# A change to a kernel

A Trainium2 kernel in raw Bass. Each change is traced through the code before it is run; then its result is given, and at the end why.

## The inputs

From the reference program:

~~~python
D_MODEL = 1024
BATCH = 1
SEQ = 512
DEPTH = 2
N_MIXERS = 2
RWKV_HEAD_SIZE = 64
RWKV_HEADS = D_MODEL // RWKV_HEAD_SIZE
DECAY_LORA = 64
AAA_LORA = 64
GATE_LORA = 160
GN_EPS = 64e-5
N_SHIFT_BRANCHES = 6
POOL_WINDOWS = (2, 4, 8, 16)
POOL_GROUPS = 4
POOL_GROUP_WIDTH = D_MODEL // POOL_GROUPS
PEER_HEADS = 8
N_KEYS = 128
N_EXPERTS = N_KEYS * N_KEYS
PEER_TOPK = 16
PEER_DK = 256
PEER_DK_HALF = PEER_DK // 2
PEER_BLOCK = 128
ALPHA = (2 * DEPTH) ** 0.25
BETA = (8 * DEPTH) ** -0.25
LN_EPS = 1e-5
N_MOD = 6
kernel_name = 'hybrid_rwkv7_pool_peer_deepnorm_adaln'
_drawn_inputs = setup_inputs
def setup_inputs(seed: int = 0) -> dict:
    key = jax.random.key(seed)
    ks = list(jax.random.split(key, 32))
    D = D_MODEL
    n_rwkv = (DEPTH + 1) // 2
    n_pool = DEPTH // 2
    H, N = RWKV_HEADS, RWKV_HEAD_SIZE
    return {
        'x': _normal(ks[0], (BATCH, SEQ, D), 1.0),
        'c': _normal(ks[1], (BATCH, D), 1.0),
        'ada_w': _normal(ks[2], (DEPTH, D, N_MOD * D), D ** -0.5),
        'ada_b': _normal(ks[3], (DEPTH, N_MOD * D), 0.02),
        'ln_g': 1.0 + _normal(ks[4], (DEPTH, 2, D), 0.05),
        'ln_b': _normal(ks[5], (DEPTH, 2, D), 0.02),
        'rw_mu': jax.random.uniform(ks[6], (n_rwkv, N_SHIFT_BRANCHES, D), jnp.float32),
        'rw_w_rkv': _normal(ks[7], (n_rwkv, 3, D, D), D ** -0.5),
        'rw_w0': jax.random.uniform(ks[8], (n_rwkv, D), jnp.float32, -6.0, -1.0),
        'rw_w1': _normal(ks[9], (n_rwkv, D, DECAY_LORA), 0.5 * D ** -0.5),
        'rw_w2': _normal(ks[10], (n_rwkv, DECAY_LORA, D), 0.5 * DECAY_LORA ** -0.5),
        'rw_a0': _normal(ks[11], (n_rwkv, D), 0.1),
        'rw_a1': _normal(ks[12], (n_rwkv, D, AAA_LORA), D ** -0.5),
        'rw_a2': _normal(ks[13], (n_rwkv, AAA_LORA, D), AAA_LORA ** -0.5),
        'rw_g1': _normal(ks[14], (n_rwkv, D, GATE_LORA), D ** -0.5),
        'rw_g2': _normal(ks[15], (n_rwkv, GATE_LORA, D), GATE_LORA ** -0.5),
        'rw_k_k': 0.85 + _normal(ks[16], (n_rwkv, D), 0.05),
        'rw_k_a': 1.0 + _normal(ks[17], (n_rwkv, D), 0.05),
        'rw_r_k': _normal(ks[18], (n_rwkv, H, N), 0.1),
        'rw_lnx_g': 1.0 + _normal(ks[19], (n_rwkv, D), 0.05),
        'rw_lnx_b': _normal(ks[20], (n_rwkv, D), 0.02),
        'rw_w_o': _normal(ks[21], (n_rwkv, D, D), BETA * D ** -0.5),
        'pl_w_in': _normal(ks[22], (n_pool, D, D), D ** -0.5),
        'pl_w_grp': _normal(ks[23], (n_pool, POOL_GROUPS, POOL_GROUP_WIDTH, POOL_GROUP_WIDTH), POOL_GROUP_WIDTH ** -0.5),
        'pl_scale': 1.0 + _normal(ks[24], (n_pool, D), 0.1),
        'pl_w_out': _normal(ks[25], (n_pool, D, D), BETA * D ** -0.5),
        'pe_w_q': _normal(ks[26], (DEPTH, D, PEER_HEADS * PEER_DK), D ** -0.5),
        'pe_keys': _normal(ks[27], (DEPTH, PEER_HEADS, 2, N_KEYS, PEER_DK_HALF), PEER_DK_HALF ** -0.5),
        'pe_u': _normal(ks[28], (DEPTH, N_EXPERTS, D), D ** -0.5),
        'pe_v': _normal(ks[29], (DEPTH, N_EXPERTS, D), BETA),
    }
def setup_inputs(seed=0):
    import zlib
    import numpy as np
    out = dict(_drawn_inputs(seed))
    spreads = {}
    factors = {'rw_w1': 2.95, 'rw_w2': 3.056, 'rw_a0': 3.197, 'rw_lnx_g': 3.126, 'rw_lnx_b': 4.54}
    for name, (base, spread) in spreads.items():
        noise = np.random.default_rng([zlib.crc32(name.encode()), seed]).standard_normal(out[name].shape)
        drawn = base * np.exp(spread * noise) if base else spread * noise
        out[name] = __import__('jax').numpy.asarray(drawn.astype(out[name].dtype))
    for name, factor in factors.items():
        out[name] = (out[name] * factor).astype(out[name].dtype)
    return out
~~~

## The kernel

This version passes the check below. Parts that the changes do not touch are left out, as marked.

~~~python
from contextlib import ExitStack
import concourse.bass as bass
from concourse import mybir
F32 = mybir.dt.float32
F32R = mybir.dt.float32r
U32 = mybir.dt.uint32
BF16 = mybir.dt.bfloat16
ALU = mybir.AluOpType
ACT = mybir.ActivationFunctionType
AX = mybir.AxisListType
P = 128
HEAD = 64
TOPK = 16
# ... lines 14 to 18 left out
N_MOD = 6
LOG_DECAY = -float(2.718281828459045 ** -0.5)
LOWEST = -3.0e38
class Chain:
    def __init__(self, eng, sem, per=0):
        self.eng, self.sem, self.per, self.base, self.n, self.turn = eng, sem, per, 0, 0, None
# ... lines 25 to 30 left out
    def wait(self):
        if self.turn is None:
            self.eng.wait_ge(self.sem, self.base + self.n)
        else:
            self.eng.wait_ge(self.sem, self.turn * self.per + (self.base + self.n))
    def enter(self, turn, first=0):
        self.base, self.n, self.turn = self.base + self.n - first * self.per, 0, turn
    def leave(self, turns):
        assert self.n == self.per, f"{self.n} signals in a turn, {self.per} said"
        self.base, self.n, self.turn = self.base + turns * self.per, 0, None
def hold(eng, spare):
    eng.sem_inc(spare, 1)
def signals(nc, ctx, prefix, made, last):
    def sem(name):
        made.append(nc.alloc_semaphore(prefix + name))
        return made[-1]
    def end():
        nc.clear_and_free_semaphores(made)
# ... lines 49 to 52 left out
class Arena:
    def __init__(self, nc, prefix, offset, end):
        self.nc, self.prefix, self.offset, self.end = nc, prefix, offset, end
    def __call__(self, name, shape, dtype=F32):
        size = 4
        for n in shape[1:]:
            size *= n
        t = self.nc.alloc_sbuf_tensor_at(f"{self.prefix}_{name}", shape, dtype, offset=self.offset)
        self.offset += (size + 31) // 32 * 32
        assert self.offset <= self.end, f"{self.prefix}_{name} ends at {self.offset} of {self.end}"
# ... lines 63 to 66 left out
BESIDE_PRODUCTS = DEPTH * N_MOD - FIRST_MODS
AT_COND, AT_BIAS = 88, 96
COLS = AT_BIAS + DEPTH * N_MOD * 8
SCAN_LEVELS = 5
HALF_P = P // 2
def scan_views(held):
    at, views = 0, {}
    for name, n in (("masks", 4 * P), ("sums", 2 * P), ("eye", HALF_P), ("pairs", HALF_P), ("levels", SCAN_LEVELS * HALF_P),
                    ("spread", 8 * P)):
        views[name] = held[:, at:at + n]
        at += n
    return views
def turn_x(pe, const, x_sb, banks, x_loaded, x_turned, h_made):
    TT, KT = x_sb.shape[1], x_sb.shape[2] // P
    for k in range(KT):
        if k >= 2:
            pe.wait_ge(h_made, k - 1)
        for t in range(TT):
            if k == 0 and x_loaded is not None:
# ... lines 86 to 99 stand in the diff
        KT, S = xT.shape[1], xT.shape[2]
        D = KT * P
        TT = S // P
        HALF = D // 2
        DL, AL, GL = p["w1"].shape[1], p["a1"].shape[1], p["g1"].shape[1]
        GR = GL - P
        NH = D // HEAD
        modT, ones = const["modT"], const["ones"]
        cols = const["cols"]
        cond, biasT, raw = const["cond"], cols[:, AT_BIAS:COLS], const["mod_raw"]
        hT = arena("hT", [P, KT, S + 1])
        xs = arena("xs", [P, 2, KT, S])
        OWN, MORE = KT, TT
        w_own = arena("w", [P, OWN, D])
        w = [w_own[:, n] for n in range(OWN)] + [rw["s"][:, n] for n in range(MORE)]
        tw, ta, tg = arena("tw", [DL + 1, S]), arena("ta", [P, S]), arena("tg", [P, 2, S])
        sq, sig, mu1 = arena("sq", [P, 2, S]), arena("sig", [P, KT]), arena("mu1", [P, 48])
        mod_acc, to_sum, bias1 = arena("mod_acc", [P, D]), arena("to_sum", [P, KT, NH]), arena("bias1", [P, 2 * KT])
        held = rw["held"]
# ... lines 119 to 137 left out
        ps = ctx.enter_context(nc.psum_tensor("rwp_ps", [P, 8, 512], F32))
# ... lines 139 to 141 left out
        x_loaded = [sem(f"x{k}_loaded") for k in range(KT)]
# ... lines 143 to 150 left out
        h_made, pad_made, row_made = sem("h_made"), sem("pad_made"), sem("row_made")
# ... lines 152 to 160 left out
        GA = TG + 2
        TA = GA + TT
        GB = TA + 1
# ... lines 164 to 174 left out
        def w_at(n, k):
            at = KT * n + k
# ... lines 177 to 179 left out
        def _(sp):
# ... lines 181 to 197 left out
            sp.dma_start(const["made"][:], const_in).then_inc(const_loaded, 16)
            for k in range(KT):
                if k + 1 < KT:
                    load_first(k + 1)
                sp.dma_start(hT[:, k, 1:S + 1], xT[:, k]).then_inc(x_loaded[k], 16)
# ... lines 203 to 225 left out
            sp.dma_start(held[:, 0:scan_in.shape[1]], scan_in).then_inc(held_loaded, 16)
# ... lines 227 to 241 left out
        def _(dve):
# ... lines 243 to 245 left out
            v.memset(hT[:, :, 0:1], 0.0).then_inc(pad_made, 1)
            dve.wait_ge(sig_made, 1)
            v.tensor_tensor(cond[:], cols[:, AT_COND:AT_BIAS], sig[:], ALU.mult).then_inc(cond_made, 1)
            v.tensor_scalar(mu1[:], cols[:, 0:48], -1.0, 1.0, ALU.mult, ALU.add).then_inc(mu1_made, 1)
# ... lines 250 to 256 left out
            def sum_first(k):
                acc = first_acc[k % 2]
# ... lines 259 to 261 left out
                for i in range(KT):
                    part = first_w[k % NF][:, :, i]
                    if i == 0:
                        v.tensor_scalar(acc, part, cond[:, 0:1], None, ALU.mult).then_inc(first_step, 1)
                    else:
                        dve.wait_ge(first_step, KT * k + i)
                        v.scalar_tensor_tensor(out=acc, in0=part, scalar=cond[:, i:i + 1], in1=acc, op0=ALU.mult,
                                               op1=ALU.add).then_inc(first_step, 1)
            def make_h(k):
# ... lines 271 to 273 left out
                v.tensor_tensor(shift_of[:, :, k:k + 1], raw_of[:, :, k:k + 1], bias_of[:, :, k:k + 1], ALU.add).then_inc(shifts_made, 1)
                dve.wait_ge(shifts_made, k + 1)
                dve.wait_ge(x_loaded[k], 16)
                v.tensor_scalar(hT[:, k, 1:S + 1], hT[:, k, 1:S + 1], modT[:, KT + k:KT + k + 1], modT[:, k:k + 1], ALU.mult,
                                ALU.add).then_inc(h_made, 1)
            def shift_part(i, n, k):
                dve.wait_ge(h_made, k + 1)
                v.tensor_scalar(xs[:, slot_of[n], k], hT[:, k, 0:S], cols[:, n * KT + k:n * KT + k + 1], None,
                                ALU.mult).then_inc(part_made, 1)
            def own_part(i, n, k):
                dve.wait_ge(part_made, i * KT + k + 1)
                v.scalar_tensor_tensor(out=xs[:, slot_of[n], k], in0=hT[:, k, 1:S + 1], scalar=mu1[:, n * KT + k:n * KT + k + 1],
                                       in1=xs[:, slot_of[n], k], op0=ALU.mult, op1=ALU.add).then_inc(xs_made, 1)
            def add_mod(n):
                k, acc = n % KT, mod_sum[n // KT % 2]
                slot, loaded = mod_at(n)
                dve.wait_ge(mod_loaded[slot], loaded)
                if k == 0:
                    if n >= 2 * KT:
                        dve.wait_ge(mod_summed, n // KT - 1)
                    v.tensor_scalar(acc, mod_w[slot], cond[:, 0:1], None, ALU.mult).then_inc(mod_used, 1)
                else:
                    dve.wait_ge(mod_used, n)
                    v.scalar_tensor_tensor(out=acc, in0=mod_w[slot], scalar=cond[:, k:k + 1], in1=acc, op0=ALU.mult,
                                           op1=ALU.add).then_inc(mod_used, 1)
# ... lines 299 to 328 left out
            v.tensor_tensor(raw[:], raw[:], biasT, ALU.add).then_inc(raw_made, 1)
# ... lines 330 to 338 left out
            v.tensor_copy(raw_rows, mod_bank[0:modT.shape[1], 0:P]).then_inc(rows_made, 1)
        @block.tensor
        def _(pe):
# ... lines 342 to 368 left out
            def term(n, k, m):
                at, _ = w_at(n, k)
# ... lines 371 to 375 left out
            def step(n, k):
                at, loaded = w_at(n, k)
                pe.wait_ge(w_loaded[at], loaded)
# ... lines 379 to 444 left out
            def gates(half):
                cs, at = slice(half * HALF, (half + 1) * HALF), (GA, GB)[half]
# ... lines 447 to 460 left out
            for m in range(KT):
                if m == 0:
# ... lines 463 to 466 left out
                    pe.transpose(mod_bank[:, 0:rows_in], mod_row, const["ident"][0:rows_in, 0:rows_in]).then_inc(mod_turned, 1)
                if m == KT // 2:
                    pe.wait_ge(raw_made, 1)
                    pe.transpose(mod_bank[0:modT.shape[1], 0:P], raw[:], const["ident"][:]).then_inc(raw_turned, 1)
# ... lines 471 to 473 left out
        def _(act):
            def take(n, out, func, width=P, bias=0.0):
                act.wait_ge(product_done, n + 1)
                nc.scalar.activation(out, ring[n % RING][0:width, :], func, bias=bias).then_inc(evacuated, 1)
# ... lines 478 to 496 left out
            for m in range(KT):
# ... lines 498 to 502 left out
                nc.scalar.activation(sq[:, m % 2], ring[(K0 + m) % RING], ACT.Square,
                                     scale=cols[:, 64 + m:65 + m]).then_inc(sq_made, 1)
# ... lines 505 to 515 left out
            nc.scalar.activation(rw["n16"][:], rw["n16"][:], ACT.Sqrt).then_inc(norm_root, 1)
# ... lines 517 to 532 left out
def phase_rwkv_scan(nc, made, const, arena, rw, p, D, S, w_o, w_out):
    with ExitStack() as ctx:
        sem = signals(nc, ctx, "scan_", made, True)
        KT, TT = D // P, S // P
# ... lines 537 to 545 left out
        cols, ident = const["cols"], const["ident"]
# ... lines 547 to 577 left out
        G = [XY[0][:, 0], XY[0][:, 1], XY[1][:, 0], XY[1][:, 1], gB[:, 0], gB[:, 1], XY[1][:, 0], XY[1][:, 1]]
# ... lines 579 to 603 left out
        def finish_y(eng, ch, K):
# ... lines 605 to 611 left out
            eng.tensor_tensor(rw["g"][:, c, rd], rw["g"][:, c, rd], yc[:], ALU.mult).then_inc(y_finished, 1)
        @block.sync
        def _(sp):
# ... lines 615 to 619 left out
            for k in range(KT):
                sp.dma_start(w_o["raw"][:, k], w_out[k * P:(k + 1) * P, :]).then_inc(wo_loaded[k], 16)
        @block.gpsimd
        def _(pool):
# ... lines 624 to 659 left out
            for k in range(SPLIT_EARLY):
                pool.wait_ge(wo_rounded, k + 1)
                g.tensor_tensor(w_o["lo"][:, k], w_o["raw"][:, k], w_o["hi"][:, k].bitcast(F32), ALU.subtract).then_inc(wo_split, 1)
        @block.vector
        def _(dve):
# ... lines 665 to 716 left out
            def take_variance(K):
                dve.wait_ge(sq_made, K + 1)
                ch(v.tensor_reduce(st2[:], heads(ysq[:]), AX.X, ALU.add))
                v.tensor_scalar(st2[:], st2[:], 1.0 / HEAD, GN_EPS, ALU.mult, ALU.add).then_inc(var_made, 1)
# ... lines 721 to 769 left out
        def _(act):
            a = nc.scalar
            def decays(K, b):
# ... lines 773 to 783 left out
                a.activation(fac[:, K // 2 % 2, of], cumB[:, ms, 0, P - 1], ACT.Exp, scale=LOG_DECAY).then_inc(exps_made, 1)
# ... lines 785 to 793 left out
            def round_wo(k):
                act.wait_ge(wo_loaded[k], 16)
                a.activation(w_o["hi"][:, k], w_o["raw"][:, k], ACT.Copy).then_inc(wo_rounded, 1)
# ... lines 797 to 1051 left out
def load_norm_rows(sp, kept, layer, which, mod_rows, ln_g, ln_b, loaded):
    D = ln_g.shape[0]
    g0 = (layer * N_MOD + 3 * which + 2) * D
    for name, row in (("gate", mod_rows[g0:g0 + D]), ("g_row", ln_g), ("b_row", ln_b)):
        sp.dma_start(kept[name][:], row.partition_broadcast(P)).then_inc(loaded, 16)
def norm_tiles(arena, sem, D, tiles):
    nt = dict(square=arena("square", [P, D]), eps=arena("eps", [P, 1]))
    nt.update({n: arena(n, [P, tiles]) for n in ("total", "mean", "sumsq", "dev")})
    nt.update({n: sem(n) for n in ("mean_made", "sq_made", "dev_made", "normed")})
    return nt
def norm_sum(nc, ch, nt, i, t, x, gate):
    v, D = nc.vector, nt["square"].shape[1]
    if i == 0:
        ch(v.memset(nt["eps"][:], LN_EPS))
    total = nt["total"][:, i:i + 1]
    ch(v.tensor_tensor(t, t, gate[:], ALU.mult))
    ch(v.scalar_tensor_tensor(out=t, in0=x, scalar=ALPHA, in1=t, op0=ALU.mult, op1=ALU.add, accum_out=total))
    v.tensor_scalar(nt["mean"][:, i:i + 1], total, -1.0 / D, None, ALU.mult).then_inc(nt["mean_made"], 1)
def norm_dev(nc, act, nt, i, t):
    a, D = nc.scalar, nt["square"].shape[1]
    mean, sumsq, dev = (nt[n][:, i:i + 1] for n in ("mean", "sumsq", "dev"))
    act.wait_ge(nt["mean_made"], i + 1)
    a.activation(nt["square"][:], t, ACT.Square, bias=mean, accum_out=sumsq).then_inc(nt["sq_made"], 1)
    act.wait_ge(nt["sq_made"], i + 1)
    a.activation(dev, sumsq, ACT.Sqrt, scale=1.0 / D, bias=nt["eps"][:]).then_inc(nt["dev_made"], 1)
def norm_out(nc, dve, ch, nt, i, t, x, g_row, b_row):
    v = nc.vector
    mean, dev = nt["mean"][:, i:i + 1], nt["dev"][:, i:i + 1]
    dve.wait_ge(nt["mean_made"], i + 1)
    dve.wait_ge(nt["dev_made"], i + 1)
    ch.send(v.reciprocal(dev, dev))
# ... lines 1083 to 1090 stand in the diff
        TT, D = xt.shape[1], xt.shape[2]
# ... lines 1092 to 1098 stand in the diff
        turned, yhi_made, ylo_made, wlo_made, y_done = sem("turned"), sem("yhi"), sem("ylo"), sem("wlo"), sem("y_done")
        block = ctx.enter_context(nc.Block())
        @block.sync
        def _(sp):
            sp.dma_start(xt[:], rows(x)).then_inc(x_loaded, 16)
            load_norm(sp, rows_loaded, kept)
# ... lines 1105 to 1109 left out
        def _(pe):
            def turn(k):
                if k >= 2:
                    pe.wait_ge(ylo_made, k - 1)
                for t in range(TT):
                    mm = pe.transpose(tb[k % 2][:, t * P:(t + 1) * P], y_rows[:, t, k * P:(k + 1) * P], const["ident"][:])
                mm.then_inc(turned, 1)
            def add(t, k):
# ... lines 1118 to 1127 left out
            for k in range(KT):
# ... lines 1129 to 1131 left out
                mm = add(0, k)
                if k + 2 < KT:
                    turn(k + 2)
            mm.then_inc(y_done, 1)
            for t in range(1, TT):
                if t >= 2:
                    pe.wait_ge(nt["normed"], t - 1)
# ... lines 1139 to 1151 stand in the diff
            ch = Chain(dve, sem("dve"))
            for k in range(KT):
                dve.wait_ge(yhi_made, k + 1)
                v.tensor_tensor(ylo[:, k], tb[k % 2], yhi[:, k].bitcast(F32), ALU.subtract).then_inc(ylo_made, 1)
            dve.wait_ge(x_loaded, 16)
            dve.wait_ge(rows_loaded, 48)
            for t in range(TT):
# ... lines 1159 to 1165 stand in the diff
        TT, D = xt.shape[1], xt.shape[2]
        KT, S = D // P, TT * P
        GROUPS = len(POOL_WINDOWS)
        TPG = KT // GROUPS
        PAD = 16
        FIRST = 4
        arena = Arena(nc, "pool", w_in["end"], arena.end)
        raw_at = arena.offset
        w, wlo = arena("w", [P, KT, D]), Arena(nc, "poollo", raw_at, arena.end)("w", [P, KT, D], F32R)
        whi = Arena(nc, "poolhi", base, arena.end)("w", [P, KT, D], F32R)
        wg = arena("wg", [P, GROUPS, TPG, TPG * P])
        h_at = arena.offset
        hT, lo = arena("hT", [P, KT, S]), Arena(nc, "poolhlo", h_at, arena.end)("lo", [P, KT, S], F32R)
        hi = arena("hi", [P, KT, S], F32R)
        zT = arena("zT", [P, KT, PAD + S])
        s_a, s_b = arena("s_a", [P, TPG, PAD + S]), arena("s_b", [P, TPG, PAD + S])
        first_inv = arena("first_inv", [P, GROUPS, PAD])
        scale_rows, scale = arena("scale_rows", [KT, P]), arena("scale", [P, KT])
        nt = norm_tiles(arena, sem, D, TT)
        ps = ctx.enter_context(nc.psum_tensor("pool_ps", [P, 8, 512], F32))
        ring, xb, cb = [ps[:, b] for b in range(KT)], [ps[:, 4], ps[:, 5]], ps[:, 6]
        yb = [ps[:, 0:2], ps[:, 2:4]]
        of_tile = [b.rearrange("p a q -> p (a q)") for b in yb]
        scale_loaded, wg_loaded, rows_loaded = sem("scale_loaded"), sem("wg_loaded"), sem("rows_loaded")
        w_loaded = [sem(f"w{k}_loaded") for k in range(KT)]
        scale_turned, scale_made, counted = sem("scale_turned"), sem("scale"), sem("counted")
        x_turned, h_made, hi_made, lo_made = sem("x_turned"), sem("h_made"), sem("hi"), sem("lo")
# ... lines 1193 to 1198 stand in the diff
            sp.dma_start(scale_rows[:], p["scale"].rearrange("(k p) -> k p", p=P)).then_inc(scale_loaded, 16)
            sp.dma_start(wg[:], p["w_grp"].rearrange("g (c p) e -> p g c e", p=P)).then_inc(wg_loaded, 16)
            for k in range(KT):
                sp.dma_start(w[:, k], p["w_out"][k * P:(k + 1) * P, :]).then_inc(w_loaded[k], 16)
            load_norm(sp, rows_loaded, kept)
        @block.gpsimd
        def _(pool):
            pool.wait_ge(lo_made, 2)
            for k in range(IN_EARLY, KT):
                nc.gpsimd.tensor_tensor(w_in["lo"][:, k], w_in["raw"][:, k], w_in["hi"][:, k].bitcast(F32),
                                        ALU.subtract).then_inc(inlo_made, 1)
            for g in range(GROUPS):
                nc.gpsimd.iota(first_inv[:, g], pattern=[[1, PAD]], base=1, channel_multiplier=0,
                               allow_small_or_imprecise_dtypes=True).then_inc(counted, 1)
        @block.tensor
        def _(pe):
            def turn(k):
                if k >= 2:
                    pe.wait_ge(h_made, k - 1)
                for t in range(TT):
                    mm = pe.transpose(xb[k % 2][:, t * P:(t + 1) * P], xt[:, t, k * P:(k + 1) * P], const["ident"][:])
                mm.then_inc(x_turned, 1)
# ... lines 1221 to 1240 left out
            pe.transpose(cb[:, 0:KT], scale_rows[:], const["ident"][0:KT, 0:KT]).then_inc(scale_turned, 1)
# ... lines 1242 to 1250 left out
            for m in range(KT):
# ... lines 1252 to 1254 left out
                for c in range(TPG):
                    mm = pe.matmul(ring[m], wg[:, g, c, (m % TPG) * P:(m % TPG + 1) * P], zT[:, g * TPG + c, PAD:PAD + S],
                                   start=(c == 0), stop=(c == TPG - 1))
                mm.then_inc(product_done, 1)
            for t in range(TT):
                if t >= 2:
                    pe.wait_ge(nt["normed"], t - 1)
                ts = slice(t * P, (t + 1) * P)
                for k in range(KT):
# ... lines 1264 to 1268 left out
                    for half in range(2):
                        ds = slice(half * 512, (half + 1) * 512)
                        for n, (a, b) in enumerate(((hi[:, k, ts], whi[:, k, ds]), (hi[:, k, ts], wlo[:, k, ds]),
                                                    (lo[:, k, ts], whi[:, k, ds]))):
# ... lines 1273 to 1278 stand in the diff
            for k in range(KT):
                act.wait_ge(h_made, k + 1)
                a.activation(hi[:, k], hT[:, k], ACT.Copy).then_inc(hi_made, 1)
            def take_z(m):
# ... lines 1283 to 1290 left out
            for m in range(FIRST, KT):
                take_z(m)
            act.wait_ge(w_loaded[KT - 1], 16)
            a.activation(whi[:, KT - 1], w[:, KT - 1], ACT.Copy).then_inc(whi_made, 1)
            act.wait_ge(scale_made, 1)
# ... lines 1296 to 1303 stand in the diff
            ch = Chain(dve, sem("dve"))
            ch.send(v.memset(zT[:, :, 0:PAD], 0.0))
            ch.send(v.memset(s_a[:, :, 0:PAD], 0.0))
            ch(v.memset(s_b[:, :, 0:PAD], 0.0))
            def make_h(k):
                dve.wait_ge(x_turned, k + 1)
                col = N_MOD * KT + k
                shift, by = const["modT"][:, col:col + 1], const["modT"][:, col + KT:col + KT + 1]
                v.tensor_scalar(hT[:, k], xb[k % 2], by, shift, ALU.mult, ALU.add).then_inc(h_made, 1)
            def split_h(k):
                dve.wait_ge(hi_made, k + 1)
                v.tensor_tensor(lo[:, k], hT[:, k], hi[:, k].bitcast(F32), ALU.subtract).then_inc(lo_made, 1)
# ... lines 1316 to 1323 left out
            v.tensor_copy(scale[:], cb[:, 0:KT]).then_inc(scale_made, 1)
# ... lines 1325 to 1332 left out
            for g, win in enumerate(POOL_WINDOWS):
# ... lines 1334 to 1344 left out
                while reach < win:
                    ch(v.tensor_tensor(dst[:, :, PAD:], src[:, :, PAD:], src[:, :, PAD - reach:PAD + S - reach], ALU.add))
# ... lines 1347 to 1353 left out
            for m in range(KT):
                dve.wait_ge(yhi_made, m + 1)
                v.scalar_tensor_tensor(out=lo[:, m], in0=ring[m], scalar=scale[:, m:m + 1], in1=hi[:, m].bitcast(F32),
                                       op0=ALU.mult, op1=ALU.subtract).then_inc(ylo_made, 1)
            dve.wait_ge(rows_loaded, 48)
            for t in range(TT):
# ... lines 1360 to 1365 stand in the diff
NU, NH, NL = 6, 3, 4
TURN = 12
NG = 8
OWN = 32
COPIES = 4
# ... lines 1371 to 1377 left out
FULL_ROWS = 4
# ... lines 1379 to 1385 left out
def phase_peer(nc, made, const, arena, kept, pe_t, name, layer, w_q, keysT, uT, u_rows, v_tab, v_rows, mod_rows, w_dram, gelu_dram,
               load_norm, dst, w_next=None):
    with ExitStack() as ctx:
        sem = signals(nc, ctx, name + "_", made, True)
        x_sb = kept["x"]
        TT, D = x_sb.shape[1], x_sb.shape[2]
        KT, S = D // P, TT * P
        DT, GT = TT - 1, TT - 1
# ... lines 1394 to 1397 left out
        G = 4
# ... lines 1399 to 1404 left out
        HALF, HALF_TILES, PIECES = GROUPS // 2, BLOCK_TILES // 2, 4
        assert LAST_TILES >= NU + HALF_TILES and GROUPS % BLOCK_TILES == 0
        UD = SD - OWN
        OT, OWN_SLOTS, HEAD_OWN = DT - 1, SLOTS // COPIES, TOPK // COPIES
        DOTS = SLOTS + OWN_SLOTS
# ... lines 1410 to 1448 left out
        hhi, hlo = pe_t["hhi"], pe_t["hlo"]
        slotT = arena("slotT", [P, 3, SD])
        over_row, over_h = Arena(nc, name + "nx", arena.offset, arena.end), Arena(nc, name + "nh", arena.offset, arena.end)
        row = arena("row", [P, NG, D])
        x_own = row[:, NG - 1]
        if w_next is not None:
            next_raw, next_lo = over_row("w", [P, KT, D]), over_h("w", [P, KT, D], F32R)
            assert over_row.offset <= arena.offset
            next_hi = Arena(nc, name + "nhi", pe_t["at"], arena.end)("w", [P, KT, D], F32R)
# ... lines 1458 to 1461 left out
        same, ending = Arena(nc, arena.prefix + "same", arena.offset, arena.end), Arena(nc, arena.prefix + "n", arena.offset, arena.end)
        norm = {n: ending(n, [P, D]) for n in ("gate", "g_row", "b_row")}
        nt = norm_tiles(ending, sem, D, TT)
        assert ending.offset <= arena.offset + 4 * (NU + NH) * KT * P
        u, ulo = arena("u", [P, NU, KT, P]), same("ulo", [P, NU, KT, P], F32R)
        uhi = arena("uhi", [P, NH, KT, P], F32R)
        gel = arena("gel", [P, NL, UD])
# ... lines 1469 to 1475 stand in the diff
        cand, crest = (kept[n][:, 0:TT * CAND].rearrange("p (t c) -> p t c", c=CAND) for n in ("b_row", "gate"))
        sc, rest = early("sc", [P, 2, TT, P]), kept["g_row"][:].rearrange("p (s t k) -> p s t k", t=TT, k=P)
        val, pos = early("val", [P, 2, TT, TOPK]), early("pos", [P, 2, TT, TOPK], U32)
        posf, posd = early("posf", [P, 2, TT, TOPK + 2], BF16), early("posd", [P, TT, TOPK], BF16)
        starts = early("starts", [P, 2, TOPK])
        best, bpos = early("best", [P, TT, TOPK]), early("bpos", [P, TT, TOPK], U32)
        half_u, half_f = early("half_u", [P, 2, TT * TOPK], U32), early("half_f", [P, 2, TT * TOPK])
        total = early("total", [P, TT * HEADS])
        slots = early("slots", [P, 3, TT, SLOTS])
        idx_f = early("idx_f", [P, 2, TOPK])
        h_rows = [kept["gate"], kept["g_row"]]
        middle = Arena(nc, arena.prefix + "m", shared, arena.end)
        wb = middle("wb", [P, 2, P, P // 2])
        hot_i = kept["b_row"][:].rearrange("p (b g q) -> p b g q", b=2, q=P)
        pair = [kept[n][:].rearrange("p (s g q) -> p s g q", s=2, q=P) for n in ("gate", "g_row")]
        late = Arena(nc, arena.prefix + "l", shared, arena.end)
        same = Arena(nc, arena.prefix + "lsame", shared, arena.end)
        vr, vlo = late("v", [P, NU, D]), same("vlo", [P, NU, D], F32R)
        wt, gl = late("wt", [P, NU // 2, 2 * DT, 2, P // 2]), late("gl", [P, NU, SD])
        vhi = late("vhi", [P, NH, D], F32R)
        phi, plo = late("phi", [P, NH, SD], F32R), late("plo", [P, NH, SD], F32R)
        pf = [kept[n][:, 0:SD] for n in ("gate", "g_row", "b_row")]
        assert len(pf) == NH
        acc = ctx.enter_context(nc.psum_tensor(f"{name}_acc", [P, TT, D], F32))
        ub = [acc[:, DT - 1, b * 512:(b + 1) * 512] for b in range(2)]
        h_g = acc_g = acc[:, GT]
        four = [acc[:, b // 2, (b % 2) * 512:(b % 2 + 1) * 512] for b in range(4)]
        qb, sb = four[0:2], [b.rearrange("p (t k) -> p t k", k=P) for b in four[0:2]]
# ... lines 1504 to 1509 stand in the diff
        less_made, all_less, exp_made, slots_made = sem("less"), sem("all_less"), sem("exp"), sem("slots")
        slots_turned, slotT_made = sem("slots_turned"), sem("slotT")
        u_loaded = [sem(f"u{q}_loaded") for q in range(NU)]
        gel_stored = [sem(f"gel{q}_stored") for q in range(NL)]
# ... lines 1514 to 1523 left out
        next_loaded = [sem(f"next{k}_loaded") for k in range(KT)] if w_next is not None else None
# ... lines 1525 to 1531 left out
        with nc.Block() as block:
            @block.sync
            def _(sp):
# ... lines 1535 to 1542 left out
                def load_head(n):
                    sp.dma_start(wq[:, n % 2].rearrange("p k e -> p (k e)"), w_q[n].rearrange("p k e -> p (k e)")).then_inc(
# ... lines 1545 to 1562 left out
                def move_idx(n):
                    sp.wait_ge(idx_made, n + 1)
                    for c in range(COPIES):
                        at = n * TOPK + c * HEAD_OWN
                        sp.dma_start(idx_own[copies[c], n * HEAD_OWN:(n + 1) * HEAD_OWN],
                                     idx[own, 0, at:at + HEAD_OWN]).then_inc(idx_moved, 16)
# ... lines 1569 to 1572 left out
                for c in range(COPIES):
                    sp.dma_start(x_own[copies[c]], x_sb[own, OT]).then_inc(h_copied, 16)
                for n in range(2):
                    at = (layer * N_MOD + 3 + n) * D
                    sp.dma_start(h_rows[n][:], mod_rows[at:at + D].partition_broadcast(P)).then_inc(h_rows_loaded, 16)
# ... lines 1578 to 1608 left out
                load_norm(sp, rows_loaded, norm)
# ... lines 1610 to 1613 left out
                if w_next is not None:
# ... lines 1615 to 1617 left out
                if dst is not None:
                    for i, t in enumerate((GT, 0, 1, 2)):
                        sp.wait_ge(nt["normed"], i + 1)
                        sp.dma_start(rows(dst)[:, t], x_sb[:, t]).then_inc(stored, 16)
# ... lines 1622 to 1629 stand in the diff
                        pe.wait_ge(wlo_made, 2 * n)
                    for s in range(2):
                        cs = slice(s * P, (s + 1) * P)
                        if n > 0:
# ... lines 1634 to 1639 stand in the diff
                                pe.matmul(qb[s], whi[:, n % 2, k, cs], hlo[:, k], start=False, stop=False)
                                mm = pe.matmul(qb[s], wlo[:, n % 2, k, cs], hhi[:, k], start=False, stop=(k == KT - 1))
                        mm.then_inc(q_done, 1)
                def scores(n):
                    for s in range(2):
# ... lines 1645 to 1648 left out
                def u_product(e):
# ... lines 1650 to 1653 left out
                    for k in range(KT):
                        for a, h in ((uhi[:, e % NH, k], hhi), (uhi[:, e % NH, k], hlo), (ulo[:, e % NU, k], hhi)):
                            mm = pe.matmul(ub[e % 2][:, 0:UD], a, h[:, k, 0:UD], start=(n == 0), stop=(n == 3 * KT - 1))
# ... lines 1657 to 1670 left out
                for e in range(ET):
# ... lines 1672 to 1681 left out
                    if e == AT_BLOCKS + OWN_TURN_AT:
                        pe.wait_ge(own_made, 1)
                        pe.matmul(four[2][:, 0:OWN], dots_turned[own], const["ident"][own, own], start=True, stop=True).then_inc(own_turned, 1)
# ... lines 1685 to 1725 left out
            def _(act):
                a = nc.scalar
                def tile_step(e):
# ... lines 1729 to 1731 left out
                    a.activation(gel[:, e % NL], ub[e % 2][:, 0:UD], ACT.Gelu).then_inc(gel_made, 1)
# ... lines 1733 to 1755 left out
                def take_slots(q):
                    act.wait_ge(slots_turned, q + 1)
                    a.activation(slotT[:, q], four[q % 2][:, 0:SD], ACT.Copy).then_inc(slotT_made, 1)
                def take_group(n):
# ... lines 1760 to 1763 left out
                    a.activation(wb[:, hh % 2, :, q * G:(q + 1) * G], hb[n % 2].rearrange("p t i -> p i t"), ACT.Copy).then_inc(taken, 1)
                def gate_group(n):
# ... lines 1766 to 1770 left out
                    for q in range(ACT_GATES):
                        a.activation(hot_i[:, n % 2, q], pair[n % 2][:, 0, q], ACT.Copy,
                                     scale=slotT[:, 0, n * G + q:n * G + q + 1]).then_inc(gated, 1)
# ... lines 1774 to 1787 left out
                for k in range(KT):
                    act.wait_ge(h_made, k + 1)
                    a.activation(hhi[:, k], hT[:, k], ACT.Copy).then_inc(hhi_made, 1)
# ... lines 1791 to 1793 left out
                for e in range(ET):
# ... lines 1795 to 1809 left out
                    if e == AT_BLOCKS + OWN_TURN_AT:
                        act.wait_ge(own_turned, 1)
                        a.activation(slotT[:, 0, UD:SD], four[2][:, 0:OWN], ACT.Copy).then_inc(own_taken, 1)
# ... lines 1813 to 1846 left out
            def _(pool):
                g = nc.gpsimd
                def fetch(table, of, at):
                    g.indirect_dma_start(row[:, at % NG], None, table, bass.IndirectOffsetOnAxis(ap=of, axis=0)).then_inc(
# ... lines 1851 to 1876 left out
                for k in range(KT):
                    pool.wait_ge(hhi_made, k + 1)
                    g.tensor_tensor(hlo[:, k], hT[:, k], hhi[:, k].bitcast(F32), ALU.subtract).then_inc(hlo_made, 1)
# ... lines 1880 to 1892 left out
                assert n_u == DOTS
# ... lines 1894 to 1901 left out
                assert n_v == SLOTS
                if w_next is not None:
                    for k in range(IN_EARLY):
                        pool.wait_ge(next_rounded, k + 1)
                        g.tensor_tensor(next_lo[:, k], next_raw[:, k], next_hi[:, k].bitcast(F32), ALU.subtract).then_inc(next_split, 1)
            @block.vector
# ... lines 1908 to 1914 stand in the diff
                ch.send(v.scalar_tensor_tensor(out=h_rows[1][:], in0=h_rows[1][:], scalar=1.0, in1=x_sb[:, GT], op0=ALU.add, op1=ALU.mult))
                ch.send(v.tensor_tensor(h_own, x_own, h_rows[0][:], ALU.add))
                ch.send(v.memset(posf[:, :, :, 0:2], 0.0))
                ch.send(v.tensor_scalar(starts[:, 1], const["iota"][:, 0:TOPK], float(FULL_ROWS * (FULL_ROWS - 1)), None, ALU.add))
                ch.wait()
                ch.send(v.scalar_tensor_tensor(out=starts[:, 0], in0=const["iota"][:, 0:TOPK], scalar=float(FULL_ROWS), in1=starts[:, 1],
                                               op0=ALU.mult, op1=ALU.min))
                ch(v.tensor_tensor(h_g, h_rows[1][:], h_rows[0][:], ALU.add))
# ... lines 1923 to 1927 left out
                def add_row(s):
                    at = DOTS + s
                    dve.wait_ge(row_loaded[at % NG], 16 * (at // NG + 1))
                    if s == 0:
                        v.tensor_scalar(acc_g, row[:, at % NG], p_g[:, 0:1], None, ALU.mult).then_inc(acc_made, 1)
                        return
                    dve.wait_ge(acc_made, s)
                    v.scalar_tensor_tensor(out=acc_g, in0=row[:, at % NG], scalar=p_g[:, s:s + 1], in1=acc_g, op0=ALU.mult,
                                           op1=ALU.add).then_inc(acc_made, 1)
# ... lines 1937 to 1953 left out
                for n in range(HEADS):
# ... lines 1955 to 1960 left out
                    at = FULL_ROWS * TOPK
                    for rows_of, cols_of, to in ((slice(0, FULL_ROWS), TOPK, slice(0, at)), (slice(FULL_ROWS, TOPK), FULL_ROWS, slice(at, CAND))):
                        shape = [P, TT, rows_of.stop - rows_of.start, cols_of]
# ... lines 1964 to 1970 left out
                    col = slice(n * TOPK, (n + 1) * TOPK)
# ... lines 1972 to 1988 left out
                    v.tensor_scalar(idx[:, :, col], idx_f[:], float(layer * ET * P), None, ALU.add).then_inc(idx_made, 1)
# ... lines 1990 to 2005 left out
                v.tensor_copy(iota_p, const["iota"][:]).then_inc(iota_made, 1)
# ... lines 2007 to 2071 left out
def hybrid_trunk(nc, x, xT, ada, ln_g, ln_b, cols_in, const_in, heads_in, scan_in, rw_w_rkv, rw_w0, rw_w1, rw_w2, rw_a1, rw_a2,
# ... lines 2073 to 2075 left out
    S, D = x.shape
    KT, TT = D // P, S // P
# ... lines 2078 to 2081 left out
    base, end = (nc.sbuf_base + 31) // 32 * 32, nc.sbuf_usable_end
    fixed = Arena(nc, "const", base, end)
    made = fixed("made", [P, 3 * P])
    const = dict(made=made, ident=made[:, 0:P], ones=made[:, P:2 * P], iota=made[:, 2 * P:3 * P],
                 cols=fixed("cols", [P, COLS]), cond=fixed("cond", [P, KT]),
                 **{n: fixed(n, [P, DEPTH * N_MOD * KT]) for n in ("modT", "mod_raw")})
    kept_at = (end - 4 * (S // P + 3) * D) // 32 * 32
    area = lambda prefix, offset=fixed.offset, end=end: Arena(nc, prefix, offset, end)
    late = lambda prefix, offset: area(prefix, offset, kept_at)
    first, second, third = [], [], []
    rwa = area("rw")
    rw = {n: rwa(n, [P, KT, S]) for n in ("rT", "kT", "aT")}
    rw.update({n: rwa(n, [P, TT, D]) for n in ("s", "v", "g")})
    rw.update(n16=rwa("n16", [D // HEAD, S]), held=rwa("held", [P, 2304]))
    pr = dict(w0=rw_w0[0], w_rkv=rw_w_rkv[0], w1=rw_w1[0], w2=rw_w2[0], a1=rw_a1[0],
              a2=rw_a2[0], g1=rw_g1[0], g2=rw_g2[0], lnx_g=rw_lnx_g[0], lnx_b=rw_lnx_b[0])
    phase_rwkv_products(nc, first, const, area("rwp", rwa.offset), rw, xT, pr, cols_in, const_in, heads_in, scan_in, ada, mod_rows)
    w_o = dict(raw=area("woraw", fixed.offset)("w", [P, KT, D]), lo=area("wolo", fixed.offset)("w", [P, KT, D], F32R),
               hi=area("wohi", fixed.offset + 4 * KT * D)("w", [P, KT, D], F32R))
    phase_rwkv_scan(nc, first, const, area("scan", rwa.offset), rw, pr, D, S, w_o, rw_w_o[0])
    keep = area("kept", kept_at)
# ... lines 2103 to 2111 stand in the diff
                          pe_keysT[layer], pe_uT[layer], pe_u, pe_v[layer * E:(layer + 1) * E], pe_v, mod_rows, w_dram, gelu_dram,
# ... lines 2113 to 2119 stand in the diff
        "pe_wqP", "pe_keysT", "pe_uT", "pe_u", "pe_v"]
def constants(np):
    p, q = np.arange(P)[:, None], np.arange(P)[None, :]
    half, j = p % HALF_P, np.arange(HALF_P)[None, :]
    one = lambda x: np.broadcast_to(x, np.broadcast_shapes(x.shape, (P, 1))).astype(np.float32)
    heads = np.concatenate([one(np.arange(16)[None, :] == 2 * m + p // HEAD) for m in range(8)], 1)
    made = np.concatenate([one(p == q), np.ones((P, P), np.float32), np.broadcast_to(q, (P, P)).astype(np.float32)], 1)
# ... lines 2127 to 2134 left out
    return made, heads, scan
def laid_out(np, inputs):
    made = dict(inputs)
# ... lines 2138 to 2147 left out
    L, D, _ = w_q.shape
# ... lines 2149 to 2154 left out
def kernel(**inputs):
# ... lines 2156 to 2161 left out
    for name in _INS:
        a = np.ascontiguousarray(inputs[name])
        arrays[f"in_{name}"] = a
        args.append(nc.dram_tensor(f"in_{name}", a.shape, mybir.dt.from_np(a.dtype), kind="ExternalInput").ap())
    args.append(nc.dram_tensor("out", arrays["in_x"].shape, F32, kind="ExternalOutput").ap())
# ... lines 2167 to 2169 left out
~~~

## The check

Each version is built for the chip and then run in the instruction-level simulator with its race detector on. The run must end, and the outputs must be finite and agree with the reference within bounds. A version can fail by a data race, a semaphore race, a deadlock, NaN or inf, wrong values, a read of memory that it has not written, or a refusal by the build. The simulator fills memory that was never written with NaN and refuses most reads of bytes that still belong to an earlier tile.

## Change 1, to the kernel above

~~~diff
--- before.py
+++ after.py
@@ -86,14 +86,32 @@
                 pe.wait_ge(x_loaded[t], 16)
             mm = pe.transpose(banks[k % 2][:, t * P:(t + 1) * P], x_sb[:, t, k * P:(k + 1) * P], const["ident"][:])
         mm.then_inc(x_turned, 1)
-def modulate(nc, dve, const, layer, which, banks, hT, at, x_turned, h_made):
-    KT, S = hT.shape[1], 512
+def modulation(const, layer, which, KT, k):
+    col = (layer * N_MOD + which) * KT + k
+    return const["modT"][:, col:col + 1], const["modT"][:, col + KT:col + KT + 1]
+def turn_ready(pe, const, x_sb, banks, ready_turned, ready_made):
+    TT, KT = x_sb.shape[1], x_sb.shape[2] // P
     for k in range(KT):
+        if k >= len(banks):
+            pe.wait_ge(ready_made, k - len(banks) + 1)
+        for t in range(TT - 1):
+            mm = pe.transpose(banks[k % len(banks)][:, t * P:(t + 1) * P], x_sb[:, t, k * P:(k + 1) * P], const["ident"][:])
+        mm.then_inc(ready_turned, 1)
+def modulate_ready(nc, act, const, layer, which, banks, hT, k, ready_turned, ready_made):
+    S = hT.shape[2] - P
+    shift, scale = modulation(const, layer, which, hT.shape[1], k)
+    act.wait_ge(ready_turned, k + 1)
+    nc.scalar.activation(hT[:, k, 0:S], banks[k % len(banks)][:, 0:S], ACT.Identity, scale=scale, bias=shift).then_inc(ready_made, 1)
+def turn_last(pe, const, x_sb, banks, x_turned):
+    TT, KT = x_sb.shape[1], x_sb.shape[2] // P
+    for k in range(KT):
+        pe.transpose(banks[k][:, 0:P], x_sb[:, TT - 1, k * P:(k + 1) * P], const["ident"][:]).then_inc(x_turned, 1)
+def modulate_last(nc, dve, const, layer, which, banks, hT, x_turned, h_made):
+    KT, S = hT.shape[1], hT.shape[2]
+    for k in range(KT):
+        shift, scale = modulation(const, layer, which, KT, k)
         dve.wait_ge(x_turned, k + 1)
-        col = (layer * N_MOD + which) * KT + k
-        shift, scale = const["modT"][:, col:col + 1], const["modT"][:, col + KT:col + KT + 1]
-        nc.vector.tensor_scalar(hT[:, k, at:at + S], banks[k % 2][:, 0:S], scale, shift, ALU.mult,
-                                ALU.add).then_inc(h_made, 1)
+        nc.vector.tensor_scalar(hT[:, k, S - P:S], banks[k][:, 0:P], scale, shift, ALU.mult, ALU.add).then_inc(h_made, 1)
 def phase_rwkv_products(nc, made, const, arena, rw, xT, p, cols_in, const_in, heads_in, scan_in, ada, mod_rows):
     with ExitStack() as ctx:
         sem = signals(nc, ctx, "rwp_", made, False)
@@ -1083,8 +1101,9 @@
     ch(v.scalar_tensor_tensor(out=t, in0=t, scalar=mean, in1=g_row[:], op0=ALU.add, op1=ALU.mult))
     v.scalar_tensor_tensor(out=x, in0=t, scalar=dev, in1=b_row[:], op0=ALU.mult, op1=ALU.add).then_inc(nt["normed"], 1)
 SPLIT_EARLY = 5
+AHEAD_OF_NORM = 2
 IN_EARLY = 5
-def phase_mixer_out(nc, made, const, arena, kept, y_rows, w, x, load_norm):
+def phase_mixer_out(nc, made, const, arena, kept, y_rows, w, x, load_norm, h_next):
     with ExitStack() as ctx:
         sem = signals(nc, ctx, "out0_", made, False)
         xt, gate, g_row, b_row = kept["x"], kept["gate"], kept["g_row"], kept["b_row"]
@@ -1092,7 +1111,9 @@
         KT, S = D // P, TT * P
         nt = norm_tiles(arena, sem, D, TT)
         yhi, ylo = arena("yhi", [P, KT, S], F32R), arena("ylo", [P, KT, S], F32R)
-        ps = ctx.enter_context(nc.psum_tensor("out0_ps", [P, 6, 512], F32))
+        ps = ctx.enter_context(nc.psum_tensor("out0_ps", [P, 8, 512], F32))
+        hb = [ps[:, b] for b in range(4, 8)]
+        ready_turned, ready_made = sem("ready_turned"), sem("ready_made")
         tb, yb = [ps[:, b] for b in (4, 5)], [ps[:, 0:2], ps[:, 2:4]]
         of_tile = [b.rearrange("p a q -> p (a q)") for b in yb]
         rows_loaded, x_loaded = sem("rows_loaded"), sem("x_loaded")
@@ -1139,13 +1160,20 @@
                 for k in range(KT):
                     mm = add(t, k)
                 mm.then_inc(y_done, 1)
+            pe.wait_ge(nt["normed"], TT - 1)
+            turn_ready(pe, const, xt, hb, ready_turned, ready_made)
         @block.scalar
         def _(act):
             for k in range(KT):
                 act.wait_ge(turned, k + 1)
                 nc.scalar.activation(yhi[:, k], tb[k % 2], ACT.Copy).then_inc(yhi_made, 1)
-            for t in range(TT):
+            for t in range(TT - 1):
                 norm_dev(nc, act, nt, t, of_tile[t % 2])
+            for k in range(AHEAD_OF_NORM):
+                modulate_ready(nc, act, const, 0, 3, hb, h_next, k, ready_turned, ready_made)
+            norm_dev(nc, act, nt, TT - 1, of_tile[(TT - 1) % 2])
+            for k in range(AHEAD_OF_NORM, KT):
+                modulate_ready(nc, act, const, 0, 3, hb, h_next, k, ready_turned, ready_made)
         @block.vector
         def _(dve):
             v = nc.vector
@@ -1159,7 +1187,7 @@
                 dve.wait_ge(y_done, t + 1)
                 norm_sum(nc, ch, nt, t, of_tile[t % 2], xt[:, t], gate)
                 norm_out(nc, dve, ch, nt, t, of_tile[t % 2], xt[:, t], g_row, b_row)
-def phase_pool_mixer(nc, made, const, arena, base, kept, w_in, load_norm, p):
+def phase_pool_mixer(nc, made, const, arena, base, kept, w_in, load_norm, p, h_next):
     with ExitStack() as ctx:
         sem = signals(nc, ctx, "pool_", made, False)
         xt, gate, g_row, b_row = kept["x"], kept["gate"], kept["g_row"], kept["b_row"]
@@ -1193,6 +1221,7 @@
         product_done, z_made, p_made = sem("product"), sem("z_made"), sem("p_made")
         w_used, inlo_made = sem("w_used"), sem("inlo")
         whi_made, wlo_made, yhi_made, ylo_made, y_done = sem("whi"), sem("wlo"), sem("yhi"), sem("ylo"), sem("y_done")
+        hb, ready_turned, ready_made = [ps[:, b] for b in range(4, 8)], sem("ready_turned"), sem("ready_made")
         block = ctx.enter_context(nc.Block())
         @block.sync
         def _(sp):
@@ -1273,6 +1302,8 @@
                             mm = pe.matmul(yb[t % 2][:, half], a, b, start=(k == 0 and n == 0), stop=(k == KT - 1 and n == 2),
                                            skip_group_check=True)
                 mm.then_inc(y_done, 1)
+            pe.wait_ge(nt["normed"], TT - 1)
+            turn_ready(pe, const, xt, hb, ready_turned, ready_made)
         @block.scalar
         def _(act):
             a = nc.scalar
@@ -1296,8 +1327,13 @@
             for m in range(KT):
                 act.wait_ge(product_done, KT + m + 1)
                 a.activation(hi[:, m], ring[m], ACT.Copy, scale=scale[:, m:m + 1]).then_inc(yhi_made, 1)
-            for t in range(TT):
+            for t in range(TT - 1):
                 norm_dev(nc, act, nt, t, of_tile[t % 2])
+            for k in range(AHEAD_OF_NORM):
+                modulate_ready(nc, act, const, 1, 3, hb, h_next, k, ready_turned, ready_made)
+            norm_dev(nc, act, nt, TT - 1, of_tile[(TT - 1) % 2])
+            for k in range(AHEAD_OF_NORM, KT):
+                modulate_ready(nc, act, const, 1, 3, hb, h_next, k, ready_turned, ready_made)
         @block.vector
         def _(dve):
             v = nc.vector
@@ -1360,6 +1396,7 @@
                 dve.wait_ge(y_done, t + 1)
                 norm_sum(nc, ch, nt, t, of_tile[t % 2], xt[:, t], gate)
                 norm_out(nc, dve, ch, nt, t, of_tile[t % 2], xt[:, t], g_row, b_row)
+H_AT = 82688
 HEAD_TILES = 7
 BETWEEN_TILES = 10
 BLOCK_TILES = 16
@@ -1469,7 +1506,9 @@
         shared = arena.offset
         early = Arena(nc, arena.prefix + "a", shared, arena.end)
         over = Arena(nc, arena.prefix + "aover", shared, arena.end)
-        hT, wq = early("hT", [P, KT, S]), early("wq", [P, 2, KT, 2 * P])
+        hT = early("hT", [P, KT, S])
+        assert shared == pe_t["h_at"]
+        wq = early("wq", [P, 2, KT, 2 * P])
         whi, wlo = over("whi", [P, 2, KT, 2 * P], F32R), over("wlo", [P, 2, KT, 2 * P], F32R)
         keyT, qT = early("keyT", [P, 2, 2, P]), early("qT", [P, 2, 2, S])
         hot = early("hot", [P, 2, TT, TOPK, TOPK], BF16)
@@ -1504,6 +1543,7 @@
         h_own = acc[:, 1]
         hb = [b.rearrange("p (t i) -> p t i", i=P) for b in four[0:2]]
         iota_p = four[3][:, 0:P]
+        hb3 = four + [acc[:, 2 + b // 2, (b % 2) * 512:(b % 2 + 1) * 512] for b in range(4)]
         x_turned, h_made, hhi_made, hlo_made = sem("x_turned"), sem("h_made"), sem("hhi"), sem("hlo")
         w_loaded = [sem("w0_loaded"), sem("w1_loaded")]
         q_done, q_taken, s_done, s_taken = sem("q_done"), sem("q_taken"), sem("s_done"), sem("s_taken")
@@ -1622,8 +1662,7 @@
                     sp.wait_ge(stored, 16 * TT)
             @block.tensor
             def _(pe):
-                turn_x(pe, const, x_sb, ub, None, x_turned, h_made)
-                pe.wait_ge(h_made, KT)
+                turn_last(pe, const, x_sb, hb3, x_turned)
                 def query(n):
                     pe.wait_ge(w_loaded[n % 2], 32 * (n // 2) + 32)
                     if n > 0:
@@ -1634,6 +1673,7 @@
                             pe.wait_ge(s_taken, 2 * n + (s - 1))
                         for k in range(KT):
                             if n == 0:
+                                pe.wait_ge(h_made, k + 1)
                                 mm = pe.matmul(qb[s], wq[:, 0, k, cs], hT[:, k], start=(k == 0), stop=(k == KT - 1))
                             else:
                                 pe.matmul(qb[s], whi[:, n % 2, k, cs], hhi[:, k], start=(k == 0), stop=False)
@@ -1908,7 +1948,7 @@
             def _(dve):
                 v = nc.vector
                 ch = Chain(dve, s_dve)
-                modulate(nc, dve, const, layer, 3, ub, hT, 0, x_turned, h_made)
+                modulate_last(nc, dve, const, layer, 3, hb3, hT, x_turned, h_made)
                 dve.wait_ge(h_rows_loaded, 32)
                 dve.wait_ge(h_copied, 16 * COPIES)
                 ch(v.scalar_tensor_tensor(out=x_own, in0=h_rows[1][:], scalar=1.0, in1=x_own, op0=ALU.add, op1=ALU.mult))
@@ -2103,9 +2143,11 @@
     kept = dict(x=keep("x", [P, TT, D]), **{n: keep(n, [P, D]) for n in ("gate", "g_row", "b_row")})
     norm_loads = lambda layer, which: lambda sp, loaded, into: load_norm_rows(sp, into, layer, which, mod_rows, ln_g[layer, which],
                                                                               ln_b[layer, which], loaded)
-    phase_mixer_out(nc, second, const, late("out0", rwa.offset), kept, rw["g"], w_o, x, norm_loads(0, 0))
     pea = late("peer", fixed.offset)
     pe_t = dict(at=fixed.offset, hhi=pea("hhi", [P, KT, S], F32R), hlo=pea("hlo", [P, KT, S], F32R))
+    pe_t["h_at"] = pea.offset + H_AT
+    h_next = late("turned", pe_t["h_at"])("hT", [P, KT, S])
+    phase_mixer_out(nc, second, const, late("out0", rwa.offset), kept, rw["g"], w_o, x, norm_loads(0, 0), h_next)
     E = pe_v.shape[0] // DEPTH
     def peer(layer, dst, w_next=None):
         return phase_peer(nc, second if layer == 0 else third, const, late(f"peer{layer}", pea.offset), kept, pe_t, f"peer{layer}", layer, pe_wqP[layer],
@@ -2113,7 +2155,7 @@
                           norm_loads(layer, 1), dst, w_next)
     w_in = peer(0, None, pl_w_in[0])
     pp = dict(w_grp=pl_w_grp[0], scale=pl_scale[0], w_out=pl_w_out[0])
-    phase_pool_mixer(nc, third, const, late("pool", pea.offset), fixed.offset, kept, w_in, norm_loads(1, 0), pp)
+    phase_pool_mixer(nc, third, const, late("pool", pea.offset), fixed.offset, kept, w_in, norm_loads(1, 0), pp, h_next)
     peer(1, out)
 _INS = ["x", "xT", "ada", "ln_g", "ln_b", "cols", "const", "heads", "scan", "rw_w_rkv", "rw_w0", "rw_w1", "rw_w2", "rw_a1", "rw_a2",
         "rw_g1", "rw_g2", "rw_lnx_g", "rw_lnx_b", "rw_w_o", "pl_w_in", "pl_w_grp", "pl_scale", "pl_w_out",
~~~

### Trace

1. Hunks in order.
   - `modulate` is replaced by `modulation`, `turn_ready`, `modulate_ready`, `turn_last` and `modulate_last`.
   - `phase_mixer_out` gets `h_next`, eight PSUM banks, `hb` = banks 4 to 7, and semaphores `ready_turned` and `ready_made`. PE gains a tail, and ACT splits its norm loop around `AHEAD_OF_NORM = 2`.
   - `phase_pool_mixer` gets the same with layer 1.
   - `phase_peer` asserts `shared == pe_t["h_at"]`, adds `hb3` (all eight banks), turns only tile 3, and moves the `h_made` wait into `query(0)`.
   - `hybrid_trunk` allocates `h_next` at `pea.offset + 82688`.

2. Shapes: KT = 8, TT = 4, S = 512. `turn_ready` writes tiles 0 to 2 into columns 0:384 of one bank. `modulate_ready` has `S = hT.shape[2] - P` = 384 and reads `[:, 0:S]` of that bank. `turn_last` writes columns 0:128, and `modulate_last` writes `hT[:, k, 384:512]`. Together the two parts cover every column of each `hT[:, k]`.

3. Arithmetic: ACT computes func(scale*in + bias) with per-partition operands, as the Trainium skill page on ScalarE states. `Identity` with `scale=scale, bias=shift` therefore equals the old mult-then-add. For layer 1 the columns are 72+k and 80+k, inside the 96 of `modT`. The old `modulate` used the same formula.

4. Can out0 deadlock? ACT runs `norm_dev` 0, 1, 2, then `modulate_ready(0)`, which needs `ready_turned` 1. PE reaches that after the t = 3 matmuls, which wait `normed` 2, and then `normed` 3. DVE gives `normed` 3 after `dev_made` 3, already sent by ACT. PE turns k = 0 to 3 without waiting. At k = 4 it wants `ready_made` 1, at k = 7 it wants 4. ACT does k = 0, 1, then `norm_dev(3)`, needing `mean_made` 4. That comes from DVE after `y_done` 4, sent before the turns. ACT then does k = 2 to 7. No cycle exists, and the pool tail has the same order.

5. Are PSUM banks 4 to 7 free in out0? Banks 4 and 5 are `tb`, read by ACT (`yhi_made`) and then DVE (`ylo_made`). DVE runs all eight `ylo` steps before its first norm, so `normed` 3 stands behind every one, and each waited for `yhi_made`. Banks 6 and 7 are new. The live `yb` tiles occupy banks 0 to 3, so ACT and DVE reading tile 3 in banks 2 and 3 meet no PE write. Reuse at k = 4 waits for ACT's read of k = 0.

6. Pool banks: `ring[4]` to `ring[7]` are last read by ACT's `hi` copies and DVE's `ylo` loop. Both precede `normed` on DVE, through the wait on `yhi_made`. `xb` and `cb` users are earlier still. Closed by `pe.wait_ge(nt["normed"], TT - 1)`.

7. Which bytes does `h_next` overwrite in out0? Relative to `fixed.offset`: six 16384-byte tensors make 98304, plus `n16` 2048 and `held` 9216 gives `rwa.offset` = 109568. `norm_tiles` takes 4096 + 32 + 4*32 = 4256, so `yhi` is [113824, 130208) and `ylo` [130208, 146592). `pea.offset` is 32768, so `h_next` is [115456, 131840). It overlaps `yhi` and `ylo`, not the norm tiles, nor `rw["g"]` at [81920, 98304), nor `w_o`, which ends at 65536.
   Is any read of `yhi` or `ylo` still open when ACT writes? Their last readers are the t = 3 matmuls. The transposes follow on PE, and matmuls start and complete in program order by the Trainium skill page on TensorE, transposes being matmuls. `ready_turned` therefore follows those reads. DVE's reads of `yhi` precede `normed`. Closed.

8. The same question in the pool. `w_in["end"]` is on an unprinted line. The chain from there is `w` 32768, `wg` 8192, `hT`/`lo` 16384, `hi` 16384. `h_next` ends at pea + 99072. `next_raw` alone takes 32768 bytes above pea, so if the end lies past it, `hi` ends at or above pea + 106496. The overlay then falls on `w_in`, `w`/`wlo`, `wg`, `lo` or `hi`, and not on `nt`. All of these are PE operands finished before the transposes complete; the vector readers of `hT` and `hi` finish before `normed`. The exact position depends on the omitted line, but no printed line gives a conflict.

9. Does PE read rows of x still changing? `norm_out` writes `x` on the instruction that increments `normed`, tiles in order 0, 1, 2, 3. At 3, tiles 0 to 2 are final; DVE is then writing only `xt[:, 3]`.

10. Peer address: `h_next` and `hT` have the same shape, and the assert forces the same start. Does 82688 equal `shared`? Printed parts give `row` 32768, `u` 24576, `uhi` 12288, then `gel` and `slotT`; the rest are left out, so the total cannot be formed. The assert would stop the build on a mismatch, and 82688 is a multiple of 32, consistent with the arena rounding. Both layers pass `pea.offset`.

11. Are tiles 0 to 2 intact when peer begins? Early buffers `wq`, `keyT` and others start after `hT`. `whi` from `over` starts at `shared` and covers `hT`, but it already did, and it is made from later query weights. Cross-phase order is carried by the block boundary, the one that already carries `kept["x"]` from DVE to PE with `x_loaded` None.

12. Peer banks: `hb3[0:4]` = banks 0 to 3, the rest banks 4 to 7. `query(0)`, s = 0, k = 0 writes `qb[0]`, bank 0, after `h_made` 1, so DVE's read of bank 0 is done. While DVE reads banks 1 to 7, PE's `query(0)` matmuls write only bank 0. For s = 1, `qb[1]` is bank 1, and all eight `h_made` have been waited for by then. Middle: k = 4 waits 5. The removed `pe.wait_ge(h_made, KT)` is thus reproduced before any later bank use.

13. DVE then writes `h_own` (banks 2, 3) and `h_g` (banks 6, 7), after its own reads of them. Could these pass the reads? DVE is strict FIFO, a `ch(...)` operation lies between, and PE's writes were joined through `x_turned` 8. ACT's `hhi` and GpSimd's `hlo` still follow `h_made` and `hhi_made`.

14. Remaining: `modulate` has no printed caller left, `hb` and `hb3` collide with nothing visible, and two semaphores are added to each mixer. The riskiest access is ACT's write of `h_next` over `yhi`/`ylo` (or the pool's `hi`/`lo`), closed by `act.wait_ge(ready_turned, k + 1)` behind the last matmuls. A pass is forecast, with the `H_AT` assert and the pool base as residual doubt.

Verdict before the run: it passes the check (chance of passing: 86 in 100).

### Result

The version read memory that it had not written, or went out of bounds.

~~~text
RuntimeError: Attempt to read data for sbuf tensor peer0a_hT_7286 (id: 103) accessed memory that's potentially conflicting with
  - turned_hT_6831 (line 60, 
~~~

## Trying a fix

The message refuses a read through `peer0a_hT_7286` (its id is 103) because the bytes belong to `turned_hT_6831`; line 60, the `alloc_sbuf_tensor_at` call in `Arena`, is that second tensor's, and the rest is cut. The change allocates `h_next` under prefix `turned`, and ACT writes its columns 0:384 in `phase_mixer_out`. `phase_peer` allocates another tensor with `early("hT", ...)`, whose own writes reach only columns 384:512, then reads all 512 in `hhi`, `hlo` and `query(0)`. The assert makes addresses equal, not owners. A repair can let both phases write, and the peer read, one tensor. Passing the tensor in `pe_t` does so for peer0 and also for peer1, whose tiles the pool mixer writes through `h_next`. The space must stay reserved in `early`, or `wq` would fall on it.

~~~diff
--- before.py
+++ after.py
@@ -1507,6 +1507,7 @@
         early = Arena(nc, arena.prefix + "a", shared, arena.end)
         over = Arena(nc, arena.prefix + "aover", shared, arena.end)
-        hT = early("hT", [P, KT, S])
         assert shared == pe_t["h_at"]
+        hT = pe_t["hT"]
+        early.offset += 4 * KT * S
         wq = early("wq", [P, 2, KT, 2 * P])
         whi, wlo = over("whi", [P, 2, KT, 2 * P], F32R), over("wlo", [P, 2, KT, 2 * P], F32R)
@@ -2148,4 +2149,5 @@
     pe_t["h_at"] = pea.offset + H_AT
     h_next = late("turned", pe_t["h_at"])("hT", [P, KT, S])
+    pe_t["hT"] = h_next
     phase_mixer_out(nc, second, const, late("out0", rwa.offset), kept, rw["g"], w_o, x, norm_loads(0, 0), h_next)
     E = pe_v.shape[0] // DEPTH
~~~

Both mixers write columns 0:384 and both peers write 384:512 through the tensor that the peers read, so no byte of a read has another owner. The reserved 4 * 8 * 512 = 16384 bytes are a multiple of 32, so `wq` and the later buffers keep their addresses. `whi` and the pool's buffers still take these bytes between uses, but the mixer and peer rewrite them before the next read. A hidden ordering fault in the new PSUM use or in peer1 remains the main risk. Chance of passing: 83 in 100.

The patched version passed the check.

The run confirms that one tensor for writer and reader meets the ownership rule in both layers; nothing was run on a chip. The patch only quiets the check: addresses, instructions and waits stay the same, and no overlap or part of the change is given up. The forecast puts the pool's buffers on these bytes, which rests on left-out lines for the base. `turn_x` keeps no printed caller, and that is harmless.

## Why change 1 failed

The rule is the check's own: most reads of bytes that still belong to an earlier tile are refused, and ownership goes by the allocated tensor, whatever its address. Before the change `modulate` wrote every column of each `hT[:, k]` through the peer's own tensor before any read, so no earlier owner was left. Which reader met the refusal first is not printed.

On a chip both names are the same addresses, and the values there are the intended ones, so the failing version should compute the same result (not run). Only the checker objects; the repair satisfies its ownership rule and moves no data.

The trace in hindsight. Step 10 stopped too soon: "`h_next` and `hT` have the same shape, and the assert forces the same start." That sentence is true, but equal address was taken as enough, and step 11 then asked only whether the bytes stay intact, not under which name they were written. Step 2 added the two parts, 384 and 128 columns, as if they were one tensor's columns; they belong to two.

Step 8 placed the pool's overlay with the base on an omitted line; its conclusion that `nt` is clear follows under the condition it states, that `w_in["end"]` lies past `next_raw`, and the patched version keeps that placement. Its sentence that all the overlaid buffers are PE operands is too wide: in the printed lines ACT reads `w` into `whi`, and GpSimd reads `w_in["raw"]`. The refusal does not come from this. Step 14 named the write over `yhi`/`ylo` (or the pool's `hi`/`lo`) as the riskiest access; under this check the read in the peer was riskier.

To carry over. When a change hands data from one phase to another through a fixed SBUF address, check that the reader uses the tensor object that was written; under this check an assert of equal offsets does not carry ownership across a second `alloc_sbuf_tensor_at`.
